# A change to a kernel

A Trainium2 kernel in Tile. Each change is traced through the code before it is run; then its result is given, and at the end why.

## The inputs

From the reference program:

~~~python
D_MODEL = 2048
BATCH = 1
SEQ = 256
DEPTH = 2
ATTN_HEADS = 8
QK_DIM = 64
V_DIM = 2 * QK_DIM
QK_WIDTH = ATTN_HEADS * 2 * QK_DIM
ATTN_WIDTH = ATTN_HEADS * V_DIM
Q_BLOCK = 128
ROPE_THETA = 10000.0
LRU_WIDTH = D_MODEL - ATTN_WIDTH
LRU_BLOCKS = 8
LRU_BLOCK = LRU_WIDTH // LRU_BLOCKS
LRU_CONV = 4
LRU_C = 8.0
D_FF = 3 * D_MODEL
FFN_CONV = 3
IN_WIDTH = 2 * QK_WIDTH + ATTN_WIDTH + 2 * LRU_WIDTH
EPS = 1e-6
kernel_name = "hymba_diffattn_rglru_convffn_trunk"
_drawn_inputs = setup_inputs
def setup_inputs(seed: int = 0) -> dict:
    key = jax.random.key(seed)
    ks = jax.random.split(key, 24)
    f32 = jnp.float32
    n = lambda k, shp, s: jax.random.normal(k, shp, f32) * s
    x = jax.random.normal(ks[0], (BATCH, SEQ, D_MODEL), f32)
    offs = jax.random.randint(ks[1], (BATCH, 1), 0, 1024, dtype=jnp.int32)
    positions = (offs + jnp.arange(SEQ, dtype=jnp.int32)[None, :]).astype(jnp.int32)
    u = jax.random.uniform(ks[2], (DEPTH, LRU_WIDTH), f32, minval=0.9, maxval=0.999)
    a0 = u ** (1.0 / LRU_C)
    lru_lambda = jnp.log(a0) - jnp.log1p(-a0)
    return {
        "x": x,
        "positions": positions,
        "attn_norm": 1.0 + n(ks[3], (DEPTH, D_MODEL), 0.02),
        "w_in": n(ks[4], (DEPTH, D_MODEL, IN_WIDTH), D_MODEL ** -0.5),
        "lambda_q1": n(ks[5], (DEPTH, QK_DIM), 0.1),
        "lambda_k1": n(ks[6], (DEPTH, QK_DIM), 0.1),
        "lambda_q2": n(ks[7], (DEPTH, QK_DIM), 0.1),
        "lambda_k2": n(ks[8], (DEPTH, QK_DIM), 0.1),
        "subln": 1.0 + n(ks[9], (DEPTH, V_DIM), 0.02),
        "lru_conv_w": n(ks[10], (DEPTH, LRU_CONV, LRU_WIDTH), LRU_CONV ** -0.5),
        "lru_conv_b": n(ks[11], (DEPTH, LRU_WIDTH), 0.01),
        "gate_a_w": n(ks[12], (DEPTH, LRU_BLOCKS, LRU_BLOCK, LRU_BLOCK), LRU_BLOCK ** -0.5),
        "gate_a_b": n(ks[13], (DEPTH, LRU_BLOCKS, LRU_BLOCK), 0.01),
        "gate_x_w": n(ks[14], (DEPTH, LRU_BLOCKS, LRU_BLOCK, LRU_BLOCK), LRU_BLOCK ** -0.5),
        "gate_x_b": n(ks[15], (DEPTH, LRU_BLOCKS, LRU_BLOCK), 0.01),
        "lru_lambda": lru_lambda,
        "lru_norm": 1.0 + n(ks[16], (DEPTH, LRU_WIDTH), 0.02),
        "w_out": n(ks[17], (DEPTH, D_MODEL, D_MODEL), D_MODEL ** -0.5),
        "mlp_norm": 1.0 + n(ks[18], (DEPTH, D_MODEL), 0.02),
        "w_up": n(ks[19], (DEPTH, D_MODEL, 2 * D_FF), D_MODEL ** -0.5),
        "ffn_conv_w": n(ks[20], (DEPTH, FFN_CONV, 2 * D_FF), FFN_CONV ** -0.5),
        "ffn_conv_b": n(ks[21], (DEPTH, 2 * D_FF), 0.01),
        "w_down": n(ks[22], (DEPTH, D_FF, D_MODEL), D_FF ** -0.5),
        "final_norm": 1.0 + n(ks[23], (D_MODEL,), 0.02),
    }
def setup_inputs(seed=0):
    import zlib
    import numpy as np
    out = dict(_drawn_inputs(seed))
    spreads = {}
    factors = {'subln': 4.165,
     'gate_a_b': 22.355,
     'gate_x_b': 8.0,
     'lru_norm': 3.698,
     'mlp_norm': 3.228,
     'ffn_conv_b': 5.909,
     'final_norm': 8.202}
    for name, (base, spread) in spreads.items():
        noise = np.random.default_rng([zlib.crc32(name.encode()), seed]).standard_normal(out[name].shape)
        drawn = base * np.exp(spread * noise) if base else spread * noise
        out[name] = __import__('jax').numpy.asarray(drawn.astype(out[name].dtype))
    for name, factor in factors.items():
        out[name] = (out[name] * factor).astype(out[name].dtype)
    return out
~~~

## The kernel

This version passes the check below. Parts that the changes do not touch are left out, as marked.

~~~python
import math
from contextlib import ExitStack
import concourse.bass as bass
import concourse.tile as tile
from concourse import mybir
from concourse._compat import with_exitstack
F32 = mybir.dt.float32
F32R = mybir.dt.float32r
I32 = mybir.dt.int32
AF = mybir.ActivationFunctionType
ALU = mybir.AluOpType
AX = mybir.AxisListType
P = 128
D_MODEL = 2048
SEQ = 256
DEPTH = 2
HEADS = 8
QK_DIM = 64
V_DIM = 128
LRU = 1024
LT = LRU // P
D_FF = 6144
EPS = 1e-6
KD = D_MODEL // P
NPAIR = KD // 2
NPH = D_FF // P // 2
UB = 16
U_IN = 40
U_OUT = 16
U_UP = 96
U_DN = 48
U_LAYER = U_IN + U_OUT + U_UP + U_DN
C_LCW, C_LCB, C_GB, C_LAM, C_LN, C_LRU = 0, 32, 40, 56, 64, 72
C_AN, C_MN, C_SUB, C_FCW, C_FCB, C_LAYER = 72, 88, 104, 105, 393, 489
C_FN = DEPTH * C_LAYER
C_ALL = C_FN + 16
K_ID, K_MASK, K_INVF, K_SIGN, K_ALL = 0, 128, 256, 257, 258
LAM_INIT = [0.8 - 0.6 * math.exp(-0.3 * l) for l in range(DEPTH)]
TWO_PI = 2.0 * math.pi
# ... lines 40 to 42 left out
MAGIC = 12582912.0
TURNS = 4096.0
SB = 8
RUN = 16
HI_SHARE = 0.65
FIRST = 4
FINE = 2
LEAD = 4
FULL = (0, 1)
HI_LEAD = 5
LO_LEAD = 4
RAW_BUFS = 3
HI_BUFS = 7
LO_BUFS = 6
@with_exitstack
def trunk_kernel(ctx: ExitStack, tc: tile.TileContext, w, x, gains, pos, cst, kc, lamv, gw, out):
    nc = tc.nc
    pe, act, dve, pool, sync = nc.tensor, nc.scalar, nc.vector, nc.gpsimd, nc.sync
    const = ctx.enter_context(tc.tile_pool(name="const", bufs=1))
    rawp = ctx.enter_context(tc.tile_pool(name="raw", bufs=RAW_BUFS))
    hip = ctx.enter_context(tc.tile_pool(name="hi", bufs=HI_BUFS))
    lop = ctx.enter_context(tc.tile_pool(name="lo", bufs=LO_BUFS))
    xhp = ctx.enter_context(tc.tile_pool(name="xh", bufs=KD))
    actp = ctx.enter_context(tc.tile_pool(name="actp", bufs=24))
    t2 = ctx.enter_context(tc.tile_pool(name="t2", bufs=8))
    t1 = ctx.enter_context(tc.tile_pool(name="t1", bufs=3))
    rp = ctx.enter_context(tc.tile_pool(name="rp", bufs=1))
    sm = ctx.enter_context(tc.tile_pool(name="sm", bufs=16))
    ps_main = ctx.enter_context(tc.tile_pool(name="ps_main", bufs=2, space=bass.MemoryType.PSUM))
    ps_sc = ctx.enter_context(tc.tile_pool(name="ps_sc", bufs=1, space=bass.MemoryType.PSUM))
    ps_t = ctx.enter_context(tc.tile_pool(name="ps_t", bufs=2, space=bass.MemoryType.PSUM))
    def tmp2(name):
        return t2.tile([P, 2, SEQ + 3], F32, tag="t2", name=name)[:, :, 0:SEQ]
    def tmp1(name, n=SEQ):
        return t1.tile([P, SEQ], F32, tag="t1", name=name)[:, 0:n]
    def small(name, n):
        return sm.tile([P, 16], F32, tag="sm", name=name)[:, 0:n]
    gain_sb = const.tile([P, 2 * KD], F32, name="gain_sb")
    cst_sb = const.tile([P, C_ALL], F32, name="cst_sb")
    kc_sb = const.tile([P, K_ALL], F32, name="kc_sb")
    lam_sb = t2.tile([P, 2, SEQ + 3], F32, tag="t2", name="lam_sb").rearrange("p a b -> p (a b)")[
        :, 0:DEPTH * 4 * QK_DIM
    ]
    pos_sb = t1.tile([P, SEQ], I32, tag="t1", name="pos_sb")
    x_sb = [const.tile([P, 2, SEQ], F32, name=f"x{i}") for i in range(NPAIR)]
    trig_sb = const.tile([P, 2, SEQ], F32, name="trig_sb")
    ones = const.tile([P, 1], F32, name="ones")
    mones = const.tile([P, 1], F32, name="mones")
    mhalf = const.tile([P, 2], F32, name="mhalf")
    half_sb = const.tile([P, 1], F32, name="half_sb")
    hb_sb = const.tile([P, DEPTH, 2 * LT], F32, name="hb_sb")
    sp2_sb = const.tile([P, DEPTH, LT], F32, name="sp2_sb")
    decay_sb = const.tile([P, DEPTH, LT], F32, name="decay_sb")
    gsub_sb = const.tile([P, DEPTH], F32, name="gsub_sb")
    nlam_sb = const.tile([P, DEPTH], F32, name="nlam_sb")
    ident = kc_sb[:, K_ID:K_ID + P]
    def ccol(l, c, n=1):
        at = l * C_LRU + c if c < C_LRU else (DEPTH - 1) * C_LRU + l * (C_LAYER - C_LRU) + c
        return cst_sb[:, at:at + n]
    raw_t, hi_t, lo_t = {}, {}, {}
    half_unit = UB * P // 2
    PROJECTED = [(0, i) for i in range(NPAIR) if i not in FULL]
# ... lines 105 to 109 left out
    for l in range(DEPTH):
        b = l * U_LAYER
        if l == 0:
# ... lines 113 to 116 left out
            order = [4, 5, 20, *range(6, 16), 21, 22, 23]
        else:
            order = [*range(0, 8)]
            for quarter in range(4):
                order += [16 + quarter, 8 + 2 * quarter, 9 + 2 * quarter]
            order += [20, 21, 22, 23]
        order += [*range(24, U_IN)]
        for half, i in PROJECTED:
            order += [U_IN + 8 * h + i for h in ((0, 1) if half is None else (half,))]
        order += [*range(U_IN + U_OUT, U_LAYER)]
        stream += [[(b + i, slice(0, UB * P))] for i in order]
    n_units = len(stream)
    state = {"load": 0, "hi": 0, "lo": 0, "blk": 0, "at": 0, "seq": 0, "side": 0}
    def new_raw(v):
        raw_t[v] = rawp.tile([P, UB * P], F32, tag="raw", name=f"raw{v}")
        return raw_t[v]
    def load_to(u):
        while state["load"] <= min(u, n_units - 1):
            v = state["load"]
            raw, at = new_raw(v), 0
            for unit, cols in stream[v]:
                n = cols.stop - cols.start
                sync.dma_start(out=raw[:, at:at + n], in_=w[unit, :, cols])
                at += n
            state["load"] += 1
    n_split = n_units * UB // SB
    def raw_part(v):
        ru, part = divmod(v, UB // SB)
        return raw_t[ru][:, part * SB * P:(part + 1) * SB * P]
    def hi_to(u):
        while state["hi"] <= min(u, n_split - 1):
            v = state["hi"]
            hi_t[v] = hip.tile([P, SB * P], F32R, tag="hi", name=f"hi{v}")
            act.activation(out=hi_t[v], in_=raw_part(v), func=AF.Copy)
            state["hi"] += 1
    def lo_to(u):
        while state["lo"] <= min(u, n_split - 1):
            v = state["lo"]
            lo_t[v] = lop.tile([P, SB * P], F32R, tag="lo", name=f"lo{v}")
            dve.tensor_tensor(out=lo_t[v], in0=raw_part(v), in1=hi_t[v].bitcast(F32), op=ALU.subtract)
            if (v + 1) % (UB // SB) == 0:
                raw_t.pop(v // (UB // SB))
            state["lo"] += 1
    deferred = []
    def defer(n, fn):
        state["seq"] += 1
        deferred.append((state["blk"] + n, state["seq"], fn))
    def steps(*pairs):
        for n, fn in pairs:
            defer(n, fn)
    def run_due(everything=False):
        while True:
            due = [d for d in deferred if everything or d[0] <= state["blk"]]
            if not due:
                return
            d = min(due, key=lambda e: e[0])
            deferred.remove(d)
            d[2]()
    def passed(blocks):
        state["blk"] += blocks
    def next_blocks(n, timed=True):
        b = state["at"]
        u, s = divmod(b, SB)
        if s == 0:
# ... lines 181 to 183 left out
            hi_to(u + HI_LEAD)
        elif s == SB // 2:
            lo_to(u + LO_LEAD)
            load_to(state["lo"] // (UB // SB) + RAW_BUFS - 1)
        state["at"] += n
        if timed:
            run_due()
            passed(n)
        return hi_t[u][:, s * P:(s + n) * P], lo_t[u][:, s * P:(s + n) * P]
    def narrow_group(dst, table, keys):
        last = len(keys) - 1
        for i, key in enumerate(keys):
            wh, wl = next_blocks(1)
            o = table[key]
            pe.matmul(out=dst, lhsT=wh, rhs=o[:, 0], start=(i == 0), stop=False)
            pe.matmul(out=dst, lhsT=wh, rhs=o[:, 1], start=False, stop=False)
            pe.matmul(out=dst, lhsT=wl, rhs=o[:, 0], start=False, stop=(i == last))
    def wide_items(bank, table, keys, first=True, last=True):
        end = len(keys) - 1
        return [(bank, table, key, first and i == 0, last and i == end) for i, key in enumerate(keys)]
    def runs(items):
        for i in range(0, len(items), RUN):
            run(items[i:i + RUN])
    def run(items):
        sides = (0, 1) if state["side"] == 0 else (1, 0)
        state["side"] = sides[1]
        taken = []
        for side in sides:
            for i, (dst, table, key, first, last) in enumerate(items):
                if side == sides[0]:
                    taken.append(next_blocks(1, timed=False))
                run_due()
                if side == 0:
                    o = table[key].rearrange("p a b -> p (a b)")
                else:
                    dst, o = dst[:, 0:SEQ], table[key][:, 0]
                pe.matmul(
                    out=dst, lhsT=taken[i][side], rhs=o, start=first and side == sides[0],
                    stop=last and side == sides[1], skip_group_check=True,
                )
                passed(HI_SHARE if side == 0 else 1.0 - HI_SHARE)
    def evacuate(pb, dst, wait=0):
        def second_halves():
            act.activation(out=dst, in_=pb[:, :, SEQ:], func=AF.Copy)
        def first_halves():
            dve.tensor_tensor(out=dst, in0=pb[:, :, 0:SEQ], in1=dst, op=ALU.add)
        steps((wait + 1, second_halves), (wait + 4, first_halves))
    def single(name):
        return banks(name)[:, 0]
    def banks(name):
        return ps_main.tile([P, 2, 512], F32, tag="main", name=name)
    def tbank(name, n=512):
        return ps_t.tile([P, 512], F32, tag="t", name=name)[:, 0:n]
    xh = {}
    def split_high(pool_, tag, name, src, scale):
        t = pool_.tile([P, 2, SEQ], F32R, tag=tag, name=name)
        act.activation(out=t[:, 0], in_=src, func=AF.Copy, scale=scale)
        return t
    def split_low(t, src, scale):
        dve.scalar_tensor_tensor(
            out=t[:, 1], in0=src, scalar=scale, in1=t[:, 0].bitcast(F32), op0=ALU.mult, op1=ALU.subtract
        )
    class Sums:
        def __init__(self, name, width):
            self.name, self.width, self.n = name, width, 0
        def add(self, sq):
            if self.n == 0:
                self.acc = rp.tile([P, 2, SEQ], F32, tag="acc", name=f"acc_{self.name}", bufs=1)
                self.kept = sq
            elif self.n == 1:
                dve.tensor_tensor(out=self.acc, in0=self.kept, in1=sq, op=ALU.add)
                self.kept = None
            else:
                dve.tensor_tensor(out=self.acc, in0=self.acc, in1=sq, op=ALU.add)
            self.n += 1
        def fold(self):
            dve.tensor_tensor(out=self.acc[:, 0], in0=self.acc[:, 0], in1=self.acc[:, 1], op=ALU.add)
        def total(self):
            ps = tbank(f"ss_{self.name}", 2)
            for tb in range(2):
                pe.matmul(
                    out=ps[:, tb:tb + 1], lhsT=self.acc[:, 0, tb * P:(tb + 1) * P], rhs=ones, start=True, stop=True
                )
            self.column([ps[:, 0:1], ps[:, 1:2]])
        def column(self, sums):
            v = small(f"v_{self.name}", 2)
            for tb in range(2):
                dve.tensor_scalar(
                    out=v[:, tb:tb + 1], in0=sums[tb], scalar1=1.0 / self.width, scalar2=EPS, op0=ALU.mult, op1=ALU.add
                )
            self.col = rp.tile([P, 2], F32, tag=f"col_{self.name[0]}", name=f"col_{self.name}", bufs=2)
            pool.tensor_tensor(out=self.col, in0=v, in1=mhalf, op=ALU.pow)
        def spread(self):
            pb = tbank(f"rb_{self.name}", SEQ)
            for tb in range(2):
                pe.matmul(
                    out=pb[:, tb * P:(tb + 1) * P], lhsT=self.col[:, tb:tb + 1].to_broadcast([P, P]), rhs=ident,
                    start=True, stop=True,
                )
            return pb
        def to_row(self):
            pb = self.spread()
            self.row = rp.tile([P, SEQ], F32, tag=f"row_{self.name[0]}", name=f"row_{self.name}", bufs=1)
            act.activation(out=self.row, in_=pb, func=AF.Copy)
        def finish(self, start):
            steps((start, self.fold), (start + 8, self.total), (start + 17, self.to_row))
        def row2(self):
            return self.row.unsqueeze(1).to_broadcast([P, 2, SEQ])
    def setup_tables():
        n, f = tmp2("turns"), tmp2("rest")
        ang, many = tmp1("ang"), tmp1("many")
        def twice(t):
            return t.unsqueeze(1).to_broadcast([P, 2, SEQ])
        def angle():
            dve.tensor_copy(out=many, in_=pos_sb)
            dve.tensor_scalar(out=ang, in0=many, scalar1=kc_sb[:, K_INVF:K_INVF + 1], scalar2=None, op0=ALU.mult)
        def coarse():
            pool.tensor_scalar(
                out=many, in0=ang, scalar1=1.0 / (TWO_PI * TURNS), scalar2=MAGIC, op0=ALU.mult, op1=ALU.add
            )
            pool.tensor_scalar(out=many, in0=many, scalar1=1.0, scalar2=-MAGIC, op0=ALU.mult, op1=ALU.add)
        def less_coarse():
            for c in (C1, C2):
                dve.scalar_tensor_tensor(
                    out=ang, in0=many, scalar=-c * TURNS, in1=ang, op0=ALU.mult, op1=ALU.add
                )
        def turns():
            for i, quarter in enumerate((0.25, 0.0)):
                pool.tensor_scalar(
                    out=n[:, i], in0=ang, scalar1=1.0 / TWO_PI, scalar2=quarter, op0=ALU.mult, op1=ALU.add
                )
            for c in (MAGIC, -MAGIC):
                pool.tensor_scalar(out=n, in0=n, scalar1=1.0, scalar2=c, op0=ALU.mult, op1=ALU.add)
        def reduced():
            dve.scalar_tensor_tensor(out=f, in0=n, scalar=-C1, in1=twice(ang), op0=ALU.mult, op1=ALU.add)
            for count, c in ((n, C2), (n, C3), (twice(many), C3 * TURNS)):
                dve.scalar_tensor_tensor(out=f, in0=count, scalar=-c, in1=f, op0=ALU.mult, op1=ALU.add)
            pool.tensor_scalar(
                out=f[:, 0], in0=f[:, 0], scalar1=1.0, scalar2=0.25 * TWO_PI, op0=ALU.mult, op1=ALU.add
            )
        def mirrored(side):
            pool.tensor_scalar(out=n, in0=f, scalar1=-1.0, scalar2=side * math.pi, op0=ALU.mult, op1=ALU.add)
        def folded(side):
            dve.tensor_tensor(out=f, in0=f, in1=n, op=ALU.min if side > 0 else ALU.max)
        def sines():
            act.activation(out=trig_sb, in_=f, func=AF.Sin)
        def signed():
            dve.tensor_scalar(
                out=trig_sb[:, 1], in0=trig_sb[:, 1], scalar1=kc_sb[:, K_SIGN:K_SIGN + 1], scalar2=None, op0=ALU.mult
            )
        steps(
            (0, angle), (8, coarse), (24, less_coarse), (30, turns), (50, reduced), (64, lambda: mirrored(1)),
            (76, lambda: folded(1)), (84, lambda: mirrored(-1)), (96, lambda: folded(-1)), (104, sines), (120, signed),
        )
    def setup_decay():
        def both(c, n):
            return cst_sb[:, 0:DEPTH * C_LRU].rearrange("p (l c) -> p l c", l=DEPTH)[:, :, c:c + n]
        def vec(name):
            return small(name, DEPTH * LT).rearrange("p (l c) -> p l c", l=DEPTH)
        lam = both(C_LAM, LT)
        e, z, z2, q = (vec(name) for name in ("e", "z", "z2", "q"))
        def exps():
            act.activation(out=e, in_=lam, func=AF.Abs)
            act.activation(out=e, in_=e, func=AF.Exp, scale=-1.0)
        def argument():
            dve.tensor_scalar(out=z, in0=e, scalar1=2.0, scalar2=None, op0=ALU.add)
            dve.reciprocal(out=z, in_=z)
            dve.tensor_mul(out=z, in0=z, in1=e)
            dve.tensor_mul(out=z2, in0=z, in1=z)
            dve.tensor_scalar(out=q, in0=z2, scalar1=1.0 / 19.0, scalar2=None, op0=ALU.mult)
        def terms(a, b):
            for i in range(a, b, -1):
                dve.scalar_tensor_tensor(
                    out=q, in0=q, scalar=1.0 / (2 * i + 1), in1=z2, op0=ALU.add, op1=ALU.mult
                )
        def close():
            dve.scalar_tensor_tensor(out=q, in0=q, scalar=1.0, in1=z, op0=ALU.add, op1=ALU.mult)
            dve.tensor_scalar(out=e, in0=lam, scalar1=-2.0, scalar2=0.0, op0=ALU.mult, op1=ALU.max)
            dve.scalar_tensor_tensor(out=sp2_sb, in0=q, scalar=4.0, in1=e, op0=ALU.mult, op1=ALU.add)
            dve.tensor_scalar(out=decay_sb, in0=sp2_sb, scalar1=-2.0, scalar2=None, op0=ALU.mult)
            dve.tensor_scalar(out=hb_sb, in0=both(C_GB, 2 * LT), scalar1=0.5, scalar2=None, op0=ALU.mult)
        steps((0, exps), (6, argument), (12, lambda: terms(8, 4)), (16, lambda: terms(4, 0)), (20, close))
    def setup_lambda():
        s = small("s", 2 * DEPTH)
        pairs = lam_sb.rearrange("p (m t b) -> p m t b", t=2, b=QK_DIM)
        def dots():
            pr = tmp2("pr")[:, 0].rearrange("p (m b) -> p m b", b=QK_DIM)
            dve.tensor_tensor(out=pr, in0=pairs[:, :, 0], in1=pairs[:, :, 1], op=ALU.mult)
            dve.reduce_sum(out=s, in_=pr, axis=AX.X)
        def exps():
            act.activation(out=s, in_=s, func=AF.Exp)
# ... lines 375 to 381 left out
                dve.tensor_scalar(
                    out=gsub_sb[:, l:l + 1], in0=ccol(l, C_SUB), scalar1=1.0 - LAM_INIT[l], scalar2=None,
                    op0=ALU.mult,
                )
        steps((0, dots), (8, exps), (16, close))
    mixed = {}
    pair = {}
    def lru_front(l, j):
        i = j % 2
        if i == 0:
            pair.clear()
            for name in ("gl", "th", "bx"):
                pair[name] = actp.tile([P, 2, SEQ], F32, tag="a", name=f"{name}{l}_{j}")
            pair["xc"] = tmp2(f"xc{l}_{j}")
        both = dict(pair)
        xc, gl = both["xc"][:, i], both["gl"][:, i]
        xg = t2.tile([P, 2, SEQ + 3], F32, tag="t2", name=f"xg{l}_{j}")
        xs, body = xg[:, 0], xg[:, :, 3:]
        cw = ccol(l, C_LCW + 4 * j, 4)
        pool.memset(xs[:, 0:3], 0.0)
        def scaled():
            dve.tensor_tensor(out=body, in0=body, in1=norms["n"].row2(), op=ALU.mult)
        def first_tap():
            act.activation(out=xc, in_=xs[:, 0:SEQ], func=AF.Identity, scale=cw[:, 0:1], bias=ccol(l, C_LCB + j))
            act.activation(out=gl, in_=body[:, 1], func=AF.Gelu_apprx_tanh)
        def taps():
            for t in range(1, 4):
                dve.scalar_tensor_tensor(
                    out=xc, in0=xs[:, t:t + SEQ], scalar=cw[:, t:t + 1], in1=xc, op0=ALU.mult, op1=ALU.add
                )
        def start(n=0):
            steps((n + 6, scaled), (n + 9, first_tap), (n + 13, taps))
            if i:
                lru_back(l, j - 1, both, n + 25)
        return body, start
    def lru_back(l, j0, both, n):
        gl, th, bx, xc = (both[name] for name in ("gl", "th", "bx", "xc"))
        y = bx
        tl = {}
        def gates():
            tl["gp"] = [tbank(f"gp{l}_{j0 + i}") for i in range(2)]
            for i in range(2):
                for g in range(2):
                    pe.matmul(
                        out=tl["gp"][i][:, g * SEQ:(g + 1) * SEQ], lhsT=gate_w[g * LT + j0 + i], rhs=xc[:, i],
                        start=True, stop=True,
                    )
            if j0 == LT - 2:
                gate_w.clear()
        def tanhs(i):
            j, gp, tr = j0 + i, tl["gp"][i], th[:, i]
            if i == 0:
                tl["ti"], tl["u"] = tmp2(f"ti{l}_{j0}"), tmp2(f"u{l}_{j0}")
            sp, rate = sp2_sb[:, l, j:j + 1], decay_sb[:, l, j:j + 1]
            act.activation(out=tr, in_=gp[:, 0:SEQ], func=AF.Tanh, scale=0.5, bias=hb_sb[:, l, j:j + 1])
            act.activation(
                out=tl["ti"][:, i], in_=gp[:, SEQ:], func=AF.Tanh, scale=0.5, bias=hb_sb[:, l, LT + j:LT + j + 1]
            )
            act.activation(out=tl["u"][:, i], in_=tr, func=AF.Exp, scale=rate, bias=rate)
            act.activation(out=tr, in_=tr, func=AF.Tanh, scale=sp, bias=sp)
        def guess():
            act.activation(out=tl["u"], in_=tl["u"], func=AF.Identity, scale=0.5, bias=half_sb)
        def gated():
            dve.scalar_tensor_tensor(out=bx, in0=tl["ti"], scalar=1.0, in1=xc, op0=ALU.add, op1=ALU.mult)
        def invert():
            t, u = tl["ti"], tl["u"]
            dve.scalar_tensor_tensor(out=t, in0=th, scalar=1.0, in1=u, op0=ALU.add, op1=ALU.mult)
            dve.scalar_tensor_tensor(out=u, in0=t, scalar=2.0, in1=u, op0=ALU.subtract, op1=ALU.mult)
        def root():
            tl["sq"] = tmp2(f"sq{l}_{j0}")
            act.activation(out=tl["sq"], in_=th, func=AF.Sqrt)
        def decay():
            act.activation(out=th, in_=tl["u"], func=AF.Identity, scale=-2.0, bias=mones)
        def force():
            sq = tl["sq"]
            dve.scalar_tensor_tensor(out=sq, in0=sq, scalar=-1.0, in1=tl["u"], op0=ALU.mult, op1=ALU.mult)
            dve.tensor_tensor(out=bx, in0=sq, in1=bx, op=ALU.mult)
        def scans():
            for i in range(2):
                dve.tensor_tensor_scan(
                    out=tl["sq"][:, i], data0=th[:, i], data1=bx[:, i], initial=0.0, op0=ALU.mult, op1=ALU.add
                )
        def gate():
            dve.tensor_tensor(out=y, in0=tl["sq"], in1=gl, op=ALU.mult)
            lru_y[j0] = y
        def square():
            act.activation(out=gl, in_=y, func=AF.Square)
        def summed():
            lru_sums[l].add(gl)
            if j0 == LT - 2:
                lru_sums[l].finish(12)
                for p in range(0, LT, 2):
                    lru_split(l, p, 36 + 20 * p)
        steps(
            (n, gates), (n + 4, lambda: tanhs(0)), (n + 8, lambda: tanhs(1)), (n + 11, guess), (n + 12, root),
            (n + 19, gated), (n + 20, invert), (n + 24, decay), (n + 26, force), (n + 31, scans), (n + 34, gate),
            (n + 40, square), (n + 46, summed),
# ... lines 479 to 482 left out
        def scaled():
            y = lru_y[j0]
            dve.tensor_tensor(out=y, in0=y, in1=lru_sums[l].row2(), op=ALU.mult)
        def high():
            for i in range(2):
                parts[i] = split_high(actp, "a", f"ml{l}_{j0 + i}", lru_y[j0][:, i], ccol(l, C_LN + j0 + i))
        def low():
            y = lru_y.pop(j0)
            for i in range(2):
                split_low(parts[i], y[:, i], ccol(l, C_LN + j0 + i))
                mixed[HEADS + j0 + i] = parts[i]
        steps((start, scaled), (start + 3, high), (start + 7, low))
    lru_sums = {}
    SEG = ((0, P), (P, 3 * P))
    vals = {}
    def attention(l, h, tabs):
# ... lines 499 to 507 left out
        def turns():
            dve.stream_shuffle(rot, qk, [(i + 16) % 32 for i in range(32)])
            dve.tensor_tensor(out=qk, in0=qk, in1=cr, op=ALU.mult)
        def rope():
            dve.tensor_tensor(out=rot, in0=rot, in1=sr, op=ALU.mult)
            dve.tensor_tensor(out=qk, in0=qk, in1=rot, op=ALU.add)
        def scores():
            s = tl["s"] = ps_sc.tile([P, 2, 512], F32, tag="sc", name=f"s{l}_{h}")
            for qb, (a, b) in enumerate(SEG):
                for c in range(2):
                    r = slice(c * QK_DIM, (c + 1) * QK_DIM)
                    pe.matmul(
                        out=s[:, c, a:b], lhsT=qk[r, 0, quarters[qb]], rhs=qk[r, 1, 0:(qb + 1) * P],
                        start=True, stop=True,
                    )
        def maxima():
            s = tl["s"]
            diag = s.rearrange("p c (b t) -> p c b t", b=2)[:, :, :, 0:P]
            mask = kc_sb[:, K_MASK:K_MASK + P].unsqueeze(1).unsqueeze(1).to_broadcast([P, 2, 2, P])
            dve.tensor_tensor(out=diag, in0=diag, in1=mask, op=ALU.add)
            for qb, (a, b) in enumerate(SEG):
                dve.reduce_max(out=mx[:, qb], in_=s[:, :, a:b], axis=AX.X)
            dve.tensor_scalar(out=mx, in0=mx, scalar1=-scale, scalar2=None, op0=ALU.mult)
        scale = QK_DIM ** -0.5
        def exps():
            s = tl["s"]
            tl["p"] = [
                actp.tile([P, 4 * P], F32, tag="a", name=f"pr{l}_{h}_{c}")[:, 0:3 * P] for c in range(2)
# ... lines 536 to 542 left out
        def weights():
            dve.reciprocal(out=tot, in_=tot)
            dve.tensor_scalar(
                out=tot[:, :, 1], in0=tot[:, :, 1], scalar1=nlam_sb[:, l:l + 1], scalar2=None, op0=ALU.mult
            )
        def second():
            p1 = tl["p"][1]
            for qb, (a, b) in enumerate(SEG):
                act.activation(out=p1[:, a:b], in_=p1[:, a:b], func=AF.Copy, scale=tot[:, qb, 1:2])
        def difference():
            p0, p1 = tl["p"]
            for qb, (a, b) in enumerate(SEG):
                dve.scalar_tensor_tensor(
                    out=p0[:, a:b], in0=p0[:, a:b], scalar=tot[:, qb, 0:1], in1=p1[:, a:b],
                    op0=ALU.mult, op1=ALU.add,
                )
        def turn():
            tb = tl["tb"] = tbank(f"at{l}_{h}", 3 * P)
            for i in range(3):
                pe.transpose(out=tb[:, i * P:(i + 1) * P], in_=tl["p"][0][:, i * P:(i + 1) * P], identity=ident)
            tl.pop("p")
        def turned():
            tl["at"] = t2.tile([P, 4 * P + 6], F32, tag="t2", name=f"at_sb{l}_{h}")[:, 0:3 * P]
            act.activation(out=tl["at"], in_=tl["tb"], func=AF.Copy)
        def values():
            at, ob = tl["at"], tbank(f"ob{l}_{h}", 2 * P)
            g, c = divmod(h, 4)
            v = [vals[g, tb][:, c * P:(c + 1) * P] for tb in range(2)]
            pe.matmul(out=ob[:, 0:P], lhsT=at[:, 0:P], rhs=v[0], start=True, stop=True)
            pe.matmul(out=ob[:, P:], lhsT=at[:, P:2 * P], rhs=v[0], start=True, stop=False)
            pe.matmul(out=ob[:, P:], lhsT=at[:, 2 * P:], rhs=v[1], start=False, stop=True)
            tl["ob"] = ob
        def squares():
            o = tl["o"] = tmp1(f"o{l}_{h}")
            for qb, r in enumerate(quarters):
                act.activation(out=o[:, r], in_=tl["ob"][:, r], func=AF.Square, accum_out=ss[:, qb:qb + 1])
        def mean():
            dve.tensor_scalar(out=ss, in0=ss, scalar1=1.0 / V_DIM, scalar2=EPS, op0=ALU.mult, op1=ALU.add)
            pool.tensor_tensor(out=rs, in0=ss, in1=mhalf, op=ALU.pow)
        def normed():
            for qb, r in enumerate(quarters):
                act.activation(out=tl["o"][:, r], in_=tl["ob"][:, r], func=AF.Copy, scale=rs[:, qb:qb + 1])
        def back():
            tb = tl["tb"] = tbank(f"ot{l}_{h}", SEQ)
            for qb, r in enumerate(quarters):
                pe.transpose(out=tb[:, r], in_=tl["o"][:, r], identity=ident)
        def high():
            tl["m"] = split_high(actp, "a", f"ma{l}_{h}", tl["tb"], gsub_sb[:, l:l + 1])
        def low():
            split_low(tl["m"], tl["tb"], gsub_sb[:, l:l + 1])
            mixed[h] = tl["m"]
        def start():
            if h == HEADS - 1:
                a, b, c = 19, 51, 83
            else:
                a, b, c = 22, 54, 98
            steps(
                (5, turns), (8, rope), (a, scores), (a + 3, maxima), (a + 10, exps), (a + 16, weights),
                (a + 19, second), (a + 22, difference), (b, turn), (b + 3, turned), (b + 12, values), (b + 15, squares),
                (b + 19, mean), (b + 24, normed), (c, back), (c + 3, high), (c + 7, low),
            )
        return qk, start
    hidden = {}
    def mlp_front(l, i):
        us = t2.tile([P, 2, SEQ + 3], F32, tag="t2", name=f"us{l}_{i}")
        pool.memset(us[:, :, 1:3], 0.0)
        body = us[:, :, 3:]
        def scaled(s=None, source=None):
            dst, row = (body, norms["m"].row2()) if s is None else (body[:, s], norms["m"].row)
            dve.tensor_tensor(out=dst, in0=dst if source is None else source, in1=row, op=ALU.mult)
        cc = tmp2(f"cc{l}_{i}")
        tiles = (i, 2 * NPH + i)
        t = actp.tile([P, 2, SEQ], F32R, tag="a", name=f"h{l}_{i}")
        def first_tap(s):
            act.activation(
                out=cc[:, s], in_=us[:, s, 1:SEQ + 1], func=AF.Identity, scale=ccol(l, C_FCW + 3 * tiles[s]),
                bias=ccol(l, C_FCB + tiles[s]),
            )
        def taps(s):
            for j in range(1, 3):
                dve.scalar_tensor_tensor(
                    out=cc[:, s], in0=us[:, s, j + 1:j + 1 + SEQ], scalar=ccol(l, C_FCW + 3 * tiles[s] + j),
                    in1=cc[:, s], op0=ALU.mult, op1=ALU.add,
                )
        def gelu():
            act.activation(out=cc[:, 0], in_=cc[:, 0], func=AF.Gelu_apprx_tanh)
        def close():
            dve.tensor_tensor(out=cc[:, 0], in0=cc[:, 0], in1=cc[:, 1], op=ALU.mult)
        def high():
            act.activation(out=t[:, 0], in_=cc[:, 0], func=AF.Copy)
        def low():
            dve.tensor_tensor(out=t[:, 1], in0=cc[:, 0], in1=t[:, 0].bitcast(F32), op=ALU.subtract)
            hidden[i] = t
        def start():
            steps(
                (5, scaled), (8, lambda: first_tap(0)), (8, lambda: first_tap(1)), (11, lambda: taps(0)),
                (12, lambda: taps(1)), (14, gelu), (18, close), (20, high), (23, low),
            )
        def by_halves(pair):
            one = pair(0)
            runs(wide_items(one, xh, features))
            steps(
                (1, lambda: act.activation(out=body[:, 0], in_=one[:, SEQ:], func=AF.Copy)),
                (3, lambda: dve.tensor_tensor(out=body[:, 0], in0=one[:, 0:SEQ], in1=body[:, 0], op=ALU.add)),
                (5, lambda: scaled(0)), (7, lambda: first_tap(0)), (9, lambda: taps(0)), (11, gelu),
            )
            two = pair(1)[:, 0:SEQ]
            narrow_group(two, xh, features)
            steps(
                (0, lambda: scaled(1, two)), (1, lambda: first_tap(1)), (3, lambda: taps(1)), (6, close),
                (8, high), (10, low),
            )
        return body, start, by_halves
    def next_operand(k, gain, tag):
        xk = x_sb[k // 2][:, k % 2]
        xh[k] = split_high(xhp, "xh", f"xh{tag}_{k}", xk, gain)
        split_low(xh[k], xk, gain)
    def square_pair(i, sums):
        sq = tmp2(f"xq_{sums.name}_{i}")
        act.activation(out=sq, in_=x_sb[i], func=AF.Square)
        sums.add(sq)
    norms = {}
    features = range(KD)
    def wide_pair(name, made):
        pb = banks(name)
        runs([item for s in range(2) for item in wide_items(pb[:, s], xh, features)])
        evacuate(pb, made[0])
        made[1]()
    def value_step(pv, k, wh, wl):
        for tb in range(2):
            run_due()
            th_, tl_ = (xh[k][:, s, tb * P:(tb + 1) * P] for s in range(2))
            pe.matmul(out=pv[:, tb], lhsT=th_, rhs=wh, start=(k == 0), stop=False)
            pe.matmul(out=pv[:, tb], lhsT=th_, rhs=wl, start=False, stop=False)
            pe.matmul(out=pv[:, tb], lhsT=tl_, rhs=wh, start=False, stop=(k == KD - 1))
            passed(2)
    def value_banks(l, g):
        return ps_sc.tile([P, 2, 512], F32, tag="sc", name=f"pv{l}_{g}")
    def value_quarter(l, g, quarter, pv):
        for k in range(4 * quarter, 4 * quarter + 4):
            wh, wl = next_blocks(4, timed=False)
            value_step(pv, k, wh, wl)
        if quarter == 3:
            defer(4, lambda: values_out(l, g, pv))
    def values_out(l, g, pv):
        for tb in range(2):
            v = actp.tile([P, 512], F32, tag="a", name=f"v{l}_{g}_{tb}")
            act.activation(out=v, in_=pv[:, tb], func=AF.Copy, scale=norms["n"].col[:, tb:tb + 1])
            vals[g, tb] = v
    def first_stage():
        fronts = [lru_front(0, j) for j in range(2)]
        rb = [banks(f"rb0_{j}") for j in range(2)]
        pv = value_banks(0, 0)
        n = norms["n"]
        tiles = KD * 8 // SB
        state["hi"] = state["lo"] = 4 * FINE // 2
        def part(table, u, g, k):
            at = (k % 2) * 4 * P
            return table[2 * u + g][:, at:at + 4 * P]
        def prepare(k):
            u = k // 2
            next_operand(k, gain_sb[:, k:k + 1], "s")
            if u >= FINE:
                if k % 2:
                    hi_to(2 * u + 1)
                    lo_to(2 * u + 1)
                return
            for g in range(2):
                v = 2 * u + g
                if k % 2 == 0:
                    hi_t[v] = hip.tile([P, SB * P], F32R, tag="hi", name=f"hi{v}")
                    lo_t[v] = lop.tile([P, SB * P], F32R, tag="lo", name=f"lo{v}")
                at = (k % 2) * 4 * P
                raw = raw_part(v)[:, at:at + 4 * P]
                act.activation(out=part(hi_t, u, g, k), in_=raw, func=AF.Copy)
                dve.tensor_tensor(
                    out=part(lo_t, u, g, k), in0=raw, in1=part(hi_t, u, g, k).bitcast(F32), op=ALU.subtract
                )
        def recurrent(k, side):
            u = k // 2
            for s in range(4):
                run_due()
                dst = rb[s // 2][:, s % 2]
                if side == 0:
                    pe.matmul(
                        out=dst, lhsT=part(hi_t, u, 0, k)[:, s * P:(s + 1) * P], rhs=xh[k].rearrange("p a b -> p (a b)"),
                        start=(k == 0), stop=(k == KD - 1), skip_group_check=True,
                    )
                else:
                    pe.matmul(
                        out=dst[:, 0:SEQ], lhsT=part(lo_t, u, 0, k)[:, s * P:(s + 1) * P], rhs=xh[k][:, 0],
                        start=False, stop=False, skip_group_check=True,
                    )
                passed(HI_SHARE if side == 0 else 1.0 - HI_SHARE)
        def values(k):
            value_step(pv, k, part(hi_t, k // 2, 1, k), part(lo_t, k // 2, 1, k))
        for k in range(0, KD + LEAD, 2):
            if k < KD:
                prepare(k)
                prepare(k + 1)
                raw_t.pop(k // 2, None)
                square_pair(k // 2, n)
                load_to(k // 2 + RAW_BUFS)
                if k == KD - 2:
                    n.finish(24)
            if k >= LEAD:
                i = k - LEAD
                if i == 0:
                    for kk in (0, 1):
                        for side in range(2):
                            recurrent(kk, side)
                        values(kk)
                else:
                    for kk, side in ((i, 0), (i, 1), (i + 1, 1), (i + 1, 0)):
                        recurrent(kk, side)
                if i == KD - 2:
                    for j, (body, start) in enumerate(fronts):
                        evacuate(rb[j], body, 4 * j)
                        start(6 + 6 * j)
                if i:
                    for kk in (i, i + 1):
                        values(kk)
                for g in range(2):
                    hi_t.pop(i + g)
                    lo_t.pop(i + g)
                if i >= KD - 6:
                    hi_to(tiles + (i - KD + 6) + 1)
                    lo_to(tiles + (i - KD + 6))
        state["at"] = tiles * SB
        defer(4, lambda: values_out(0, 0, pv))
    gate_w = {}
    def load_gates(l):
        for i in range(4):
            t = actp.tile([P, 4, P], F32, tag="a", name=f"gw{l}_{i}")
            sync.dma_start(out=t, in_=gw[l][:, 4 * i:4 * i + 4])
            for b in range(4):
                gate_w[4 * i + b] = t[:, b]
    def later_inputs():
        load_gates(0)
        sync.dma_start(out=kc_sb[:, P:], in_=kc[:, P:])
        sync.dma_start(out=pos_sb, in_=pos[0].partition_broadcast(P))
        sync.dma_start(out=cst_sb[:, DEPTH * C_LRU:], in_=cst[:, DEPTH * C_LRU:])
        sync.dma_start(out=lam_sb, in_=lamv[0].partition_broadcast(P))
    def add_group(pb, k):
        xk = x_sb[k // 2][:, k % 2]
        for s in range(2):
            dve.tensor_tensor(out=xk, in0=pb[:, s * SEQ:(s + 1) * SEQ], in1=xk, op=ALU.add)
    def add_pair(pb, i):
        for s in range(2):
            dve.tensor_tensor(out=x_sb[i], in0=pb[:, :, s * SEQ:(s + 1) * SEQ], in1=x_sb[i], op=ALU.add)
    def final_gain(k):
        xk = x_sb[k // 2][:, k % 2]
        act.activation(out=xk, in_=xk, func=AF.Copy, scale=cst_sb[:, C_FN + k:C_FN + k + 1])
    def closing_norm(pb):
        n = norms["n"]
        ss = [tbank(f"ss_last_{tb}", 1) for tb in range(2)]
        sq = tmp2("sq_last")
        def add_square(s):
            act.activation(out=sq[:, s], in_=x_sb[-1][:, s], func=AF.Square)
        def add_sums(src, start=False, stop=False):
            for tb in range(2):
                pe.matmul(out=ss[tb], lhsT=src[:, tb * P:(tb + 1) * P], rhs=ones, start=start, stop=stop)
        add_square(0)
        final_gain(KD - 2)
        steps(
            (2, n.fold), (12, lambda: add_sums(n.acc[:, 0], start=True)), (14, lambda: add_sums(sq[:, 0])),
        )
        narrow_group(pb[:, 0:SEQ], hidden, range(NPH, 2 * NPH))
        dve.tensor_tensor(out=x_sb[-1][:, 1], in0=pb[:, 0:SEQ], in1=x_sb[-1][:, 1], op=ALU.add)
        add_square(1)
        add_sums(sq[:, 1], stop=True)
        final_gain(KD - 1)
        n.column(ss)
        rows = n.spread().unsqueeze(1).to_broadcast([P, 2, SEQ])
        for i in range(NPAIR):
            dve.tensor_tensor(out=x_sb[i], in0=x_sb[i], in1=rows, op=ALU.mult)
            (sync if i % 2 else nc.scalar).dma_start(out=out[:, 2 * i:2 * i + 2], in_=x_sb[i])
    def wake_clock():
        zeros = actp.tile([P, 2, SEQ], F32, tag="a", name="zeros")
        dve.memset(zeros, 0.0)
        woken = tbank("woken")
        for _ in range(2):
            pe.matmul(out=woken, lhsT=zeros[:, 0, 0:P], rhs=zeros, start=True, stop=True)
        seen = small("seen", 1)
        defer(8, lambda: dve.tensor_copy(out=seen, in_=woken[:, 0:1]))
    with tc.manual_schedule():
        nc.scalar.dma_start(out=gain_sb, in_=gains)
        for k in range(2 * FINE):
            u, part = divmod(k, 2)
            raw = new_raw(u) if part == 0 else raw_t[u]
            if k and part == 0:
                sync.dma_start(out=x_sb[u], in_=x[:, k:k + 2])
# ... lines 835 to 859 left out
        for l in range(DEPTH):
            last = l == DEPTH - 1
            lru_sums[l] = Sums(f"l{l}", LRU)
            norm = norms["n"]
            if l:
                load_gates(l)
            else:
                defer(24, later_inputs)
                defer(60, setup_decay)
                defer(100, setup_lambda)
                defer(150, setup_tables)
                first_stage()
            for j in range(0 if l else 2, LT):
                wide_pair(f"rb{l}_{j}", lru_front(l, j))
                if l and 3 <= j < LT - 1:
                    if j == 3:
                        pv = value_banks(l, 0)
                    value_quarter(l, 0, j - 3, pv)
                if l == 0 and j == 2:
                    pv = value_banks(l, 1)
                    value_quarter(l, 1, 0, pv)
            if l:
                pv = value_banks(l, 1)
            for quarter in range(1 - l, 4):
                value_quarter(l, 1, quarter, pv)
            tabs = rp.tile([P, 2, SEQ], F32, tag="tabs", name=f"tabs{l}", bufs=1)
            dve.tensor_tensor(out=tabs, in0=trig_sb, in1=norm.row2(), op=ALU.mult)
            for h in range(HEADS):
                wide_pair(f"qk{l}_{h}", attention(l, h, tabs))
            mn = norms["m"] = Sums(f"m{l}", D_MODEL)
            for n, (half, i) in enumerate(PROJECTED):
                if n == len(PROJECTED) - 1:
                    for s in range(2):
                        k, pb = 2 * i + s, single(f"po{l}_{half}_{i}_{s}")
                        runs(wide_items(pb, mixed, range(HEADS)))
                        add_group(pb, k)
                        next_operand(k, ccol(l, C_MN + k), f"m{l}")
                    square_pair(i, mn)
                    break
                pb = banks(f"po{l}_{half}_{i}")
                items = [[], []]
                for s in range(2):
                    if half != 1:
                        items[s] += [wide_items(pb[:, s], mixed, range(HEADS, HEADS + LT), last=half is not None)]
                    if half != 0:
                        items[s] += [wide_items(pb[:, s], mixed, range(HEADS), first=half is not None)]
                runs([item for parts in zip(*items) for part in parts for item in part])
                add_pair(pb, i)
                if half != 0:
                    for k in (2 * i, 2 * i + 1):
                        next_operand(k, ccol(l, C_MN + k), f"m{l}")
                    square_pair(i, mn)
            mixed.clear()
            mn.finish(13)
            for half in range(2):
                for i in range(half * NPH, (half + 1) * NPH):
                    made = mlp_front(l, i)
                    if i % NPH == NPH - 1:
                        made[2](lambda s: banks(f"pu{l}_{i}_{s}")[:, 0])
                    else:
                        wide_pair(f"pu{l}_{i}", made)
                if half:
                    norms["n"] = Sums("n_last" if last else f"n{l}", D_MODEL)
                keys = range(half * NPH, (half + 1) * NPH)
                def arrived(k):
                    if half and not last:
                        next_operand(k, ccol(l + 1, C_AN + k), f"n{l}")
                for i in range(NPAIR):
                    if i < NPAIR - 1:
                        pb = banks(f"pd{l}_{half}_{i}")
                        runs([item for s in range(2) for item in wide_items(pb[:, s], hidden, keys)])
                        add_pair(pb, i)
                        for k in (2 * i, 2 * i + 1):
                            arrived(k)
                    elif last and half:
                        pb = single(f"pd{l}_{half}_{i}_0")
                        runs(wide_items(pb, hidden, keys))
                        add_group(pb, 2 * i)
                        break
                    else:
                        pb = [single(f"pd{l}_{half}_{i}_{s}") for s in range(2)]
                        both = [item for b in pb for item in wide_items(b, hidden, keys)]
                        runs(both[:2 * RUN])
                        defer(2, lambda k=2 * i, pb=pb: add_group(pb[0], k))
                        defer(4, lambda k=2 * i: arrived(k))
                        runs(both[2 * RUN:])
                        add_group(pb[1], 2 * i + 1)
                        arrived(2 * i + 1)
                    if half:
                        square_pair(i, norms["n"])
                        if last:
                            for k in (2 * i, 2 * i + 1):
                                final_gain(k)
                if not (last and half):
                    hidden.clear()
            if not last:
                norms["n"].finish(13)
        closing_norm(single("pd_closing"))
def _feature_order():
    rows = []
    for c in range(2):
        for quad in range(2):
            for half in range(2):
                rows += [c * QK_DIM + half * 32 + quad * 16 + i for i in range(16)]
    return rows
def _weight_stream(np, w_in, w_out, w_up, w_down):
    units = np.empty((DEPTH * U_LAYER, P, UB, P), np.float32)
    order = np.array(_feature_order())
    for l in range(DEPTH):
        b = l * U_LAYER
        wi = w_in[l].reshape(KD, P, U_IN, P)
        for j in range(LT):
            xg = np.stack([wi[:, :, 24 + j], wi[:, :, 32 + j]])
            units[b + 2 * j:b + 2 * j + 2] = xg.reshape(2, UB, P, P).transpose(0, 2, 1, 3)
        if l == 0:
            first = units[0:FIRST].reshape(FIRST, P, KD, P).transpose(2, 0, 1, 3)
            units[0:FIRST] = first.reshape(FIRST, UB, P, P).transpose(0, 2, 1, 3)
        wv = w_in[l][:, 2048:3072].reshape(4, 4, P, 2, 4, P).transpose(3, 0, 2, 1, 4, 5)
        units[b + 16:b + 24] = wv.reshape(8, P, UB, P)
        for h in range(HEADS):
            units[b + 24 + 2 * h] = wi[:, :, h][:, :, order].transpose(1, 0, 2)
            units[b + 25 + 2 * h] = wi[:, :, HEADS + h][:, :, order].transpose(1, 0, 2)
        b += U_IN
        for half, rows in enumerate((slice(1024, 2048), slice(0, 1024))):
            wo = w_out[l][rows].reshape(8, P, 8, 2, P).transpose(2, 1, 3, 0, 4)
            units[b + 8 * half:b + 8 * half + 8] = wo.reshape(8, P, UB, P)
        b += U_OUT
        wu = w_up[l].reshape(KD, P, 2, 2 * NPH, P)
        wd = w_down[l].reshape(2, NPH, P, KD, P)
        for half in range(2):
            part = wu[:, :, :, half * NPH:(half + 1) * NPH].transpose(3, 2, 1, 0, 4)
            units[b:b + 2 * NPH] = part.reshape(2 * NPH, P, UB, P)
            b += 2 * NPH
            dn = wd[half].transpose(2, 0, 1, 3).reshape(24, UB, P, P).transpose(0, 2, 1, 3)
            units[b:b + 24] = dn
            b += 24
    return units.reshape(DEPTH * U_LAYER, P, UB * P)
def _columns(np, a):
    a = np.asarray(a)
    return np.ascontiguousarray(a.reshape(-1, P).T)
def kernel(
    x, positions, attn_norm, w_in, lambda_q1, lambda_k1, lambda_q2, lambda_k2, subln, lru_conv_w, lru_conv_b,
    gate_a_w, gate_a_b, gate_x_w, gate_x_b, lru_lambda, lru_norm, w_out, mlp_norm, w_up, ffn_conv_w, ffn_conv_b,
    w_down, final_norm,
):
    import numpy as np
    import concourse.bacc as bacc
    from concourse.bass_utils import run_bass_kernel_spmd
    f = lambda a: np.asarray(a)
    packed = []
    for l in range(DEPTH):
# ... lines 1011 to 1049 left out
    args = [
        nc.dram_tensor(n, a.shape, mybir.dt.from_np(a.dtype), kind="ExternalInput").ap() for n, a in arrays.items()
    ]
    args.append(nc.dram_tensor("out_0", (P, KD, SEQ), F32, kind="ExternalOutput").ap())
# ... lines 1054 to 1056 left out
    got = np.asarray(r.results[0]["out_0"])
    return np.ascontiguousarray(got.transpose(1, 0, 2).reshape(D_MODEL, SEQ).T)[None]
~~~

## The check

Each version is built for the chip and then run in the instruction-level simulator with its race detector on. The run must end, and the outputs must be finite and agree with the reference within bounds. A version can fail by a data race, a semaphore race, a deadlock, NaN or inf, wrong values, a read of memory that it has not written, or a refusal by the build. The simulator fills memory that was never written with NaN and refuses most reads of bytes that still belong to an earlier tile. Tile gives a tile its slot at its first write; tiles of one tag take their slots in the order in which the code first writes them, while other ready work may be reordered; a deadlock over slots is found when the kernel is built.

## Change 1, to the kernel above

~~~diff
--- before.py
+++ after.py
@@ -228,8 +228,6 @@
         def first_halves():
             dve.tensor_tensor(out=dst, in0=pb[:, :, 0:SEQ], in1=dst, op=ALU.add)
         steps((wait + 1, second_halves), (wait + 4, first_halves))
-    def single(name):
-        return banks(name)[:, 0]
     def banks(name):
         return ps_main.tile([P, 2, 512], F32, tag="main", name=name)
     def tbank(name, n=512):
@@ -412,7 +410,7 @@
         def start(n=0):
             steps((n + 6, scaled), (n + 9, first_tap), (n + 13, taps))
             if i:
-                lru_back(l, j - 1, both, n + 25)
+                lru_back(l, j - 1, both, n + (25 if l else 30))
         return body, start
     def lru_back(l, j0, both, n):
         gl, th, bx, xc = (both[name] for name in ("gl", "th", "bx", "xc"))
@@ -594,6 +592,8 @@
         def start():
             if h == HEADS - 1:
                 a, b, c = 19, 51, 83
+            elif h == 0:
+                a, b, c = 22, 63, 98
             else:
                 a, b, c = 22, 54, 98
             steps(
@@ -744,7 +744,7 @@
                 square_pair(k // 2, n)
                 load_to(k // 2 + RAW_BUFS)
                 if k == KD - 2:
-                    n.finish(24)
+                    n.finish(32)
             if k >= LEAD:
                 i = k - LEAD
                 if i == 0:
@@ -758,7 +758,7 @@
                 if i == KD - 2:
                     for j, (body, start) in enumerate(fronts):
                         evacuate(rb[j], body, 4 * j)
-                        start(6 + 6 * j)
+                        start(10 + 6 * j)
                 if i:
                     for kk in (i, i + 1):
                         values(kk)
@@ -890,7 +890,7 @@
             for n, (half, i) in enumerate(PROJECTED):
                 if n == len(PROJECTED) - 1:
                     for s in range(2):
-                        k, pb = 2 * i + s, single(f"po{l}_{half}_{i}_{s}")
+                        k, pb = 2 * i + s, tbank(f"po{l}_{half}_{i}_{s}")
                         runs(wide_items(pb, mixed, range(HEADS)))
                         add_group(pb, k)
                         next_operand(k, ccol(l, C_MN + k), f"m{l}")
@@ -915,7 +915,7 @@
                 for i in range(half * NPH, (half + 1) * NPH):
                     made = mlp_front(l, i)
                     if i % NPH == NPH - 1:
-                        made[2](lambda s: banks(f"pu{l}_{i}_{s}")[:, 0])
+                        made[2](lambda s: tbank(f"pu{l}_{i}_{s}"))
                     else:
                         wide_pair(f"pu{l}_{i}", made)
                 if half:
@@ -932,12 +932,12 @@
                         for k in (2 * i, 2 * i + 1):
                             arrived(k)
                     elif last and half:
-                        pb = single(f"pd{l}_{half}_{i}_0")
+                        pb = tbank(f"pd{l}_{half}_{i}_0")
                         runs(wide_items(pb, hidden, keys))
                         add_group(pb, 2 * i)
                         break
                     else:
-                        pb = [single(f"pd{l}_{half}_{i}_{s}") for s in range(2)]
+                        pb = [tbank(f"pd{l}_{half}_{i}_{s}") for s in range(2)]
                         both = [item for b in pb for item in wide_items(b, hidden, keys)]
                         runs(both[:2 * RUN])
                         defer(2, lambda k=2 * i, pb=pb: add_group(pb[0], k))
@@ -954,7 +954,7 @@
                     hidden.clear()
             if not last:
                 norms["n"].finish(13)
-        closing_norm(single("pd_closing"))
+        closing_norm(tbank("pd_closing"))
 def _feature_order():
     rows = []
     for c in range(2):
~~~

### Trace

**1. The diff, hunk by hunk.**
- `single` is removed. It gave the first bank of a two-bank `main` tile from `ps_main`, bufs=2.
- `lru_front.start`: the layer-0 call of `lru_back` moves from offset 25 to 30. Gates, tanhs, scans and the sums shift by five blocks.
- `attention.start`: head 0 gets b = 63 instead of 54 for `turn` through `normed`.
- `n.finish(24)` becomes 32, which moves fold, total and to_row of the first norm.
- `start(6 + 6 * j)` becomes `start(10 + 6 * j)` for the first two fronts.
- The last projection halves, `by_halves`, the last `pd` pairs, `pd{l}_{half}_{i}_0` and `pd_closing` all become `tbank`: pool `ps_t`, tag "t", bufs=2, one bank each.

**2. PSUM space and leftovers of `single`.** `ps_main` holds 2 × 2 banks, `ps_sc` 2 and `ps_t` 2: eight, unchanged. A `tbank` is [P, 512] fp32, exactly one 2 KiB bank, and the matmuls write 512 or 256 columns of it. The five users of `single`/`banks(...)[:, 0]` are all replaced, so no printed call to the removed name remains.

**3. Is the first norm's row made before it is read?** `n.finish(32)` is traced at k = 14, before the i = 10 work. Each step advances 8 in `recurrent` (two k, four columns, 0.65 + 0.35) and 8 in `values`. The fronts start after i = 10, i = 12 and the recurrent part of i = 14, at 16 + 16 + 8 = 40. `to_row` is due at 32 + 17 = 49. The first `scaled` is due at 40 + 10 + 6 = 56, the second at 62. `values_out` is due at 48 + 4 = 52 and reads `col`, made by `total` at 40. `self.row` and `self.col` therefore exist first, and the evacuations (41, 44 and 45, 48) come before `scaled`.

**4. Layer-0 gates at +30.** For the last pair, `summed` lands 76 after its start, and `finish(12)` puts `total` at 96 and `to_row` at 105. `lru_split` starts at 76 + 36 + 20p, after the row. Three value quarters take 48 blocks and head 0's weights 32, so head 0 starts near 80 and its `turn` comes near 143. The short `total` and `spread` tiles end before that. `lru_split` is partly left out, so nothing more is claimed there.

**5. Head 0 with b = 63.** `difference` is at 22 + 22 = 44, before `turn` at 63. `turned` is at 66, `values` 75, `squares` 78, `mean` 82, `normed` 87, `back` 98. Head 1 is 32 later: its `turn` is at 86, while `ob0` lives to 87. That is two "t" tiles. Its `values` is at 98, with `back` of head 0 also at 98: two again. The order of writes and reads is sound.

**6. Projection halves on "t".** Each half runs eight hi/lo products into one tile and `add_group(pb, k)` reads it at once. The second half uses the other slot. The attention steps fall due long before the last element of `PROJECTED`, and no unrelated "t" tile is printed inside. The start flag goes to the first-side product with `first`, on a fresh bank.

**7. `by_halves`.** `one` is written by 16 items, then read by steps at +1 and +3, which run inside `narrow_group`. `two` is the second slot. `mn.finish(13)` puts total and row at 21 and 30, in the first MLP pairs and not at i = 23. At most two tiles are live.

**8. The last `pd` pairs.** `both` has 48 items. The first 32 cover all 24 of `pb[0]` and 8 of `pb[1]`. `add_group(pb[0])` is due 2 later, during the remaining 16. Two slots suffice. `finish(13)` follows later, after both `add_group` calls are traced or due.

**9. `pd1_1_7_0`.** `runs(wide_items(pb, hidden, keys))` fills one slot and `add_group(pb, 2 * i)` reads it immediately. The slot can be released before the closing needs a second one.

**10. `closing_norm(tbank("pd_closing"))`: how many "t" tiles are live?** The function also takes `ss = [tbank(f"ss_last_{tb}", 1) for tb in range(2)]`. That makes three tiles of a tag with two slots, so their first writes matter.
- `narrow_group(pb[:, 0:SEQ], hidden, range(NPH, 2 * NPH))` runs 24 blocks of three matmuls. Block 0 writes `pd_closing` with `start=True`: slot one.
- `steps((2, n.fold), (12, ...add_sums(n.acc[:, 0], start=True)), ...)` falls due through `run_due()` in `next_blocks(1)`, at about block 12. `add_sums` writes `ss[0]`, which takes slot two, then `ss[1]`, which needs a third.
- About twelve blocks of `pd_closing` matmuls follow on the same engine. Its last accumulation has `stop=(i == last)` at block 23.

**11. Can a slot come free for `ss_last_1`?** `pd_closing` is last read by `dve.tensor_tensor(out=x_sb[-1][:, 1], in0=pb[:, 0:SEQ], ...)`, after `narrow_group`, so it needs the PE matmuls standing behind the `ss_last_1` write. `ss_last_0` is last read by `n.column(ss)`, after `add_sums(sq[:, 1], stop=True)`, which needs that DVE add and also writes `ss_last_1`. In traced PE order, the `ss_last_1` matmul waits on a release that needs later PE matmuls. Kept in that order, the PE queue cannot pass the blocked write. Before the change `pd_closing` sat in "main", and the two sums had "t" to themselves.

**12. Could reordering open the cycle?** The data alone would let the remaining `pd_closing` matmuls run first, if the scheduler moved them ahead of the blocked write. The code is traced inside `with tc.manual_schedule():`; that suggests the traced order is kept. Some doubt remains.

**13. Weighing.** The offset hunks close by their block counts, and the other moved tiles stay within two slots. The closing puts three overlapping tiles on a two-slot tag, with the first release behind the blocked PE write. The forecast is a slot deadlock at `ss_last_1`, found at the build.

Verdict before the run: it deadlocks (chance of passing: 10 in 100).

### Result

The version deadlocked.

~~~text
DeadlockException: Deadlock detected!
Tile ss_last_1_20712 (needed by I-20754, InstMatmult from kernel.py::804) is waiting for a slot of tag 't' of pool 'ps_t' (bufs=2); all of that tag's slots are held by pd_closing_20710, ss_last_0_20711.
If the tiles on a line above must be live at the same time, raise bufs= for their tag or give some of them another tag.
  line 1054, in kernel: with tile.TileContext(nc) as tc:
~~~

## Trying a fix

Steps 10 and 11 found this fault: `ss_last_1` is the tile waiting for tag 't' of `ps_t` (bufs=2), held by `pd_closing` and `ss_last_0`. The two sums need storage outside that tag, in separate banks; one free two-bank `main` tile supplies it and leaves `pd_closing` where the change put it.

~~~diff
--- before.py
+++ after.py
@@ -796,5 +796,6 @@
     def closing_norm(pb):
         n = norms["n"]
-        ss = [tbank(f"ss_last_{tb}", 1) for tb in range(2)]
+        ss_both = banks("ss_last")
+        ss = [ss_both[:, tb, 0:1] for tb in range(2)]
         sq = tmp2("sq_last")
         def add_square(s):
~~~

Only `pd_closing` then holds a "t" slot during `narrow_group`, and the later `spread` tile can take the other. Tag "main" has no new user after `pd1_1_6`, whose `add_pair` releases it. The PSUM total stays at eight banks. Each sum keeps its own bank, so neither `start=True` clears the other's bits. The remaining risk is a race or wrong values in the moved offsets, hidden because the build stopped first; the block counts make it small. Chance of passing: 90 in 100.

The patched version passed the check.

The run confirms that the build now orders the closing and that the values agree; the version was not run on a chip. The patch cures the fault for the check and keeps every hunk, giving up one two-bank `main` slot for two columns. In the forecast, "Tag "main" has no new user after `pd1_1_6`" is false as worded: `ss_last` is one. The offset hunks were not tested alone.

## Why change 1 failed

The deciding rule is that all tiles of one tag share `bufs` slots, each held until its tile's last access. It comes from `bufs=2` of `ps_t`, the check's slot rule and the message. Before the change, `single` kept the closing accumulator on tag "main", so only the two sums held "t" during the accumulation.

On a chip. The build stops while the instructions are being ordered, so no program exists and nothing reaches a chip.

The trace in hindsight. Steps 10 and 11 decided it, and their conclusion holds. The recounts agree: 40 blocks from `n.finish(32)` to the fronts, 76 for `summed`, `turn` near 143, 48 items split 32 and 16, and the due point after 12 of 24 blocks.

Step 12 rested on a guess, "that suggests the traced order is kept"; the deadlock settles that the later `pd_closing` matmuls were not moved ahead of the `ss_last_1` write. Step 4 met the left-out part of `lru_split`, and step 6 used `PROJECTED`, whose full construction is left out. The patched version keeps the offset hunks and all the `tbank` moves, `pd_closing` among them, so together with the sums on "main" they raised no failure.

To carry over. When a PSUM accumulator is moved to another tag, count the accumulator, the tiles of that tag still in use at its first matmul, and those first written between that matmul and its last read, including those in deferred steps that fall due inside its accumulation loop. If they exceed `bufs`, check whether every holder's last read depends on instructions traced behind the blocked write.
